# A change to a kernel

A Trainium2 kernel in Tile. Each change is traced through the code before it is run; then its result is given, and at the end why.

## The inputs

From the reference program:

~~~python
D_MODEL = 1024
BATCH = 1
SEQ = 256
DEPTH = 1
D_RNN = D_MODEL
RNN_BLOCKS = 8
RNN_BLOCK_W = D_RNN // RNN_BLOCKS
CONV_RNN = 4
RG_LRU_C = 8.0
DIFF_HEADS = 4
DIFF_HEAD_DIM = 64
DIFF_QK = DIFF_HEADS * 2 * DIFF_HEAD_DIM
DIFF_WIDTH = DIFF_HEADS * 2 * DIFF_HEAD_DIM
FOX_HEADS = 8
FOX_HEAD_DIM = 64
FOX_WIDTH = FOX_HEADS * FOX_HEAD_DIM
N_BUCKETS = 32
MAX_EXACT = N_BUCKETS // 2
MAX_DISTANCE = 128
Q_BLOCK = 128
D_FF = ((8 * D_MODEL // 3 + 127) // 128) * 128
CONV_FFN = 3
N_BRANCH = 3
EPS = 1e-6
IN_WIDTHS = (D_RNN, D_RNN, DIFF_QK, DIFF_QK, DIFF_WIDTH, FOX_WIDTH, FOX_WIDTH, FOX_WIDTH, FOX_HEADS, N_BRANCH * D_MODEL)
N_IN = int(sum(IN_WIDTHS))
IN_SPLITS = tuple(int(v) for v in np.cumsum(IN_WIDTHS)[:-1])
DEPTH_2 = 2
HEAD_DIM = 64
DIL_PATTERNS = ((128, 1), (512, 4), (2048, 16))
DIL_HEADS = 4
N_DIL_SUB = DIL_HEADS * len(DIL_PATTERNS)
DIL_QKV = N_DIL_SUB * HEAD_DIM
DIL_OUT = DIL_HEADS * HEAD_DIM
DIL_BLOCK = 64
WIN_HALF = 128
WIN_BLOCK = 128
def setup_inputs(seed=0):
    out = dict(first_inputs(seed))
    for name, value in second_inputs(seed + 1).items():
        if name != "x":
            out[name + "_2"] = value
    return out
def setup_inputs(seed=0):
    import zlib
    import numpy as np
    out = dict(_drawn_inputs(seed))
    spreads = {}
    factors = {'rg_b_r': 8.0,
     'rg_b_i': 8.0,
     'diff_lq1': 6.818,
     'diff_subln_g': 3.142,
     'gate_b': 5.478,
     'norm_mix_2': 2.96,
     'b_gate_2': 2.991,
     'sink_logit_2': 22.264,
     'norm_final_2': 7.691}
    for name, (base, spread) in spreads.items():
        noise = np.random.default_rng([zlib.crc32(name.encode()), seed]).standard_normal(out[name].shape)
        drawn = base * np.exp(spread * noise) if base else spread * noise
        out[name] = __import__('jax').numpy.asarray(drawn.astype(out[name].dtype))
    for name, factor in factors.items():
        out[name] = (out[name] * factor).astype(out[name].dtype)
    return out
~~~

## The kernel

This version passes the check below. Parts that the changes do not touch are left out, as marked.

~~~python
import math
from contextlib import ExitStack
import numpy as np
import concourse.bass as bass
import concourse.tile as tile
from concourse import mybir
from concourse._compat import with_exitstack
F32 = mybir.dt.float32
F32R = mybir.dt.float32r
AF = mybir.ActivationFunctionType
ALU = mybir.AluOpType
AX = mybir.AxisListType
PSUM = bass.MemoryType.PSUM
DRAM = bass.MemoryType.DRAM
P = 128
T = 256
D = 1024
KT = D // P
CH = 2048
NEG = -1.0e30
EPS = 1e-6
DFF_T = 22
def _places(widths):
    at, places = 0, {}
    for n, w in widths:
        places[n] = (at, w)
        at += w
    return places, at
PV, NPV = _places([("final_g", 8), ("norm_mix", 16), ("b_gate", 32), ("norm_ffn", 16), ("router", 512)])
P1, NP1 = _places([
    ("norm1_g", 8), ("conv_w", 32), ("conv_b", 8), ("b_r", 8), ("b_i", 8), ("rg_a", 8), ("subln", 1),
    ("gate_b", 24), ("norm2_g", 8), ("fconv_w", 132), ("fconv_b", 44), ("fox_b", 1), ("rel", 4), ("w_f", 64),
    ("cmask", 128), ("onehot", 384),
])
CV, NCV = _places([("ident", 128), ("ones_d", 1), ("ones_h", 1), ("slot", 32), ("sum4", 16)])
WIN_SLOPES = [2.0 ** (-8.0 * i / 16) for i in range(1, 17)]
DIL_SLOPES = [2.0 ** (-8.0 * i / 12) for i in range(1, 13)]
WIN_PAIRS = [(i, 4 + i) for i in range(4)] + [(8 + i, 12 + i) for i in range(4)]
R1, R2A, R2B, NSPLIT = 4, 5, 6, 3
ENDS = ((0, 512), (512, 256), (768, 256))
STOP = None
class _Stop(Exception):
    pass
class _Pool:
    def __init__(self, tc, **k):
        self.tc, self.k = tc, k
    def __enter__(self):
        self.p = self.tc.alloc_tile_pool(**self.k)
        return self.p
    def __exit__(self, *e):
        self.p.release()
@with_exitstack
def tile_net(ctx: ExitStack, tc: tile.TileContext, a, out, dbg=None):
    nc = tc.nc
    dbg = dbg or {}
    def dump(name, src):
        if name in dbg:
            nc.sync.dma_start(dbg[name], src)
        if STOP == name:
            raise _Stop
    cp = ctx.enter_context(_Pool(tc, name="const", bufs=1))
    hp = ctx.enter_context(_Pool(tc, name="act", bufs=1))
    qp = ctx.enter_context(_Pool(tc, name="work", bufs=1))
    sp = ctx.enter_context(_Pool(tc, name="split", bufs=NSPLIT))
    ring = ctx.enter_context(_Pool(tc, name="ring", bufs=R1, side="right"))
    x = hp.tile([P, KT, T], F32, name="x", tag="x")
    pv = cp.tile([P, NPV], F32, name="pv")
    cv = cp.tile([P, NCV], F32, name="cv")
    bc = cp.tile([P, 320], F32, name="bc")
    first = ring.tile([P, CH], F32, name="w", tag="w")
    p1 = None
    def start(pool):
        nonlocal p1
        p1 = pool.tile([P, NP1], F32, name="p1", tag="p1")
        vecs = P1["cmask"][0]
# ... lines 76 to 84 left out
    def vec(name, i=0, q0=0, q1=P):
        if name in PV:
            return pv[q0:q1, PV[name][0] + i : PV[name][0] + i + 1]
        return p1[q0:q1, P1[name][0] + i : P1[name][0] + i + 1]
    def con(name):
        at, w = CV[name]
        return cv[:, at : at + w]
    def one(name, q1=P):
        at, w = P1[name]
        return p1[:q1, at : at + w]
    ident = con("ident")
    eps = cp.tile([P, 1], F32, name="eps")
    nc.vector.memset(eps, EPS)
    def pairs(ps):
        return ps.rearrange("p (n t) -> p n t", n=2)
    turn = [0]
    def load(src):
        w = ring.tile([P, CH], F32, name="w", tag="w")
        nc.sync.dma_start(w, src)
        return w
    def split_w(sp, w, hf):
        s = slice(hf * 1024, hf * 1024 + 1024)
        wh = sp.tile([P, 1024], F32R, name="wh", tag="wh")
        wl = sp.tile([P, 1024], F32R, name="wl", tag="wl")
        nc.scalar.copy(wh, w[:, s])
        turn[0] += 1
        eng = nc.gpsimd if turn[0] % 2 == 0 else nc.vector
        eng.tensor_tensor(wl, w[:, s], wh.bitcast(F32), op=ALU.subtract)
        return wh, wl
    def mm3(ps, wh, wl, xh, xl, first, last):
        nc.tensor.matmul(ps, wh, xh, start=first, stop=False)
        nc.tensor.matmul(ps, wh, xl, start=False, stop=False)
        nc.tensor.matmul(ps, wl, xh, start=False, stop=last)
    def dense_tile(ps, wh, wl, h):
        for k in range(KT):
            b = slice(k * P, k * P + P)
            mm3(ps, wh[:, b], wl[:, b], h[0][:, k, :], h[1][:, k, :], k == 0, k == KT - 1)
    def dense_pair(ps, w, sp, h, begun=None):
        for n in range(2):
            wh, wl = begun if begun and n == 0 else split_w(sp, w, n)
            dense_tile(ps[:, n, :], wh, wl, h)
    def dense_tok(psA, psB, w, sp, h):
        hh, hl = h
        for hf in range(2):
            wh, wl = split_w(sp, w, hf)
            for t, ps in ((0, psA), (1, psB)):
                tk = slice(t * P, t * P + P)
                for kk in range(4):
                    k = hf * 4 + kk
                    b = slice(kk * 256, kk * 256 + 256)
                    mm3(ps, hh[:, k, tk], hl[:, k, tk], wh[:, b], wl[:, b], k == 0, k == KT - 1)
    def split_act(hi, lo, src):
        nc.scalar.copy(hi, src)
        nc.vector.tensor_tensor(lo, src, hi.bitcast(F32), op=ALU.subtract)
    def act_pair():
        return tuple(hp.tile([P, KT, T], F32R, name=f"H{c}", tag=f"H{c}") for c in "ab")
    def new_acc(name="acc"):
        return cp.tile([P, T], F32, name=name, tag=name, bufs=1)
    def square_in(acc, src, first, scale=1.0):
        if first:
            nc.scalar.activation(acc, src, AF.Square, scale=scale)
            return
        sq = cp.tile([P, T], F32, name="sq", tag="sq", bufs=2)
        nc.scalar.activation(sq, src, AF.Square, scale=scale)
        nc.vector.tensor_tensor(acc, acc, sq, op=ALU.add)
    def feed(h, k, gain):
        nc.scalar.activation(h[0][:, k, :], x[:, k, :], AF.Copy, scale=gain)
        nc.vector.scalar_tensor_tensor(
            h[1][:, k, :], x[:, k, :], gain, h[0][:, k, :].bitcast(F32), op0=ALU.mult, op1=ALU.subtract
        )
    def mean_tok(ps, o, acc):
        for t in range(2):
            nc.tensor.matmul(
                ps[:, o + t : o + t + 1], acc[:, t * P : t * P + P], con("ones_d"), start=True, stop=True
            )
    def over_sqrt(name, ms):
        r = cp.tile([P, 2], F32, name=name, tag=name, bufs=1)
        nc.scalar.activation(r, ms, AF.Sqrt, bias=eps)
        nc.vector.reciprocal(r, r)
        return r
    def rms_tok(acc, ps, name="rtok"):
        mean_tok(ps, 0, acc)
        return over_sqrt(name, ps[:, 0:2])
    def spread(ps, r, n=2):
        for t in range(n):
            nc.tensor.matmul(
                ps[:, t * P : t * P + P], r[:, t : t + 1].to_broadcast([P, P]), ident, start=True, stop=True
            )
    def rms_all(r, ps, name="rms"):
        spread(ps, r)
        R = cp.tile([P, T], F32, name=name, tag=name, bufs=1)
        nc.scalar.copy(R, ps[:, :T])
        return R
    def over_rms(dst, ps, R, n=2):
        nc.vector.tensor_tensor(dst, ps, R.unsqueeze(1).to_broadcast([P, n, T]), op=ALU.mult)
    def log1p_exp_neg_abs(tp, y, w, np_):
        def t(nm):
            return tp.tile([np_, w], F32, name=nm, tag=f"{nm}{w}", bufs=1)
# ... lines 183 to 195 left out
        return acc
    def gelu2(dst, u):
        nc.scalar.activation(dst, u, AF.Square, scale=math.sqrt(0.044715))
        nc.vector.scalar_tensor_tensor(dst, dst, 1.0, u, op0=ALU.add, op1=ALU.mult)
        nc.scalar.activation(dst, dst, AF.Tanh, scale=math.sqrt(2.0 / math.pi))
        nc.vector.scalar_tensor_tensor(dst, dst, 1.0, u, op0=ALU.add, op1=ALU.mult)
    def conv(dst, u, wname, bname, taps, stride, i):
        nc.scalar.activation(
            dst, u, AF.Identity, bias=vec(bname, i), scale=vec(wname, (taps - 1) * stride + i)
        )
        for s in range(1, taps):
            nc.vector.scalar_tensor_tensor(
                dst[:, s:], u[:, : T - s], vec(wname, (taps - 1 - s) * stride + i), dst[:, s:],
                op0=ALU.mult, op1=ALU.add,
            )
    def to_T(blocks, pp, dst):
        n = len(blocks)
        ps = pp.tile([P, 512], F32, name="ps_t", tag="t")
        for i, b in enumerate(blocks):
            nc.tensor.transpose(ps[:, i * P : i * P + P], b, ident)
        nc.scalar.copy(dst, ps[:, : n * P])
    def merge(M, i, tg, parts, tp, tags=("m0", "m1")):
        m0 = tp.tile([P, T], F32, name="m0", tag=tags[0], bufs=2)
        for b, ps in enumerate(parts):
            if b == 0:
                nc.vector.scalar_tensor_tensor(m0, tg[b], 1.0, ps, op0=ALU.add, op1=ALU.mult)
            else:
                m1 = tp.tile([P, T], F32, name="m1", tag=tags[1], bufs=2)
# ... lines 224 to 229 left out
    def first_block():
        with ExitStack() as es:
            def pool(name, bufs=1, **k):
                return es.enter_context(_Pool(tc, name=name, bufs=bufs, **k))
# ... lines 234 to 238 left out
            def psd():
                return pp.tile([P, 512], F32, name="ps_d", tag="d", bufs=3)
            def pss():
                return pp.tile([P, 512], F32, name="ps_s", tag="s", bufs=2)
            def psv():
                return pp.tile([P, 512], F32, name="ps_v", tag="v", bufs=1)
# ... lines 245 to 249 left out
            Y = yp.tile([P, 2, 16, T], F32R, name="Y", tag="Y")
            hb = rp.tile([P, 40], F32, name="hb", tag="hb")
# ... lines 252 to 254 left out
            Q = qp.tile([P, 6, 4, T], F32, name="Q", tag="Q")
# ... lines 256 to 258 left out
            nck = rp.tile([8, T], F32, name="nck", tag="nck")
            rms = rtok = None
            def decay():
# ... lines 262 to 266 left out
                with _Pool(tc, name="b1n", bufs=1) as tp:
                    wf = tp.tile([P, 2, 64], F32R, name="wf", tag="wf", bufs=1)
# ... lines 269 to 273 left out
                    fl = tp.tile([8, T], F32, name="fl", tag="fl", bufs=1)
# ... lines 275 to 279 left out
                    one8 = tp.tile([8, T], F32, name="one8", tag="one8", bufs=1)
                    nc.vector.memset(one8, 1.0)
                    nc.vector.tensor_tensor_scan(nck, one8, fl, 0.0, op0=ALU.mult, op1=ALU.add)
            def qk(dst, c0, mid=None):
                for i in range(2):
                    ps = pairs(psd())
                    if c0 + i == 0:
                        dense_pair(ps, first, sp, h, begun)
                    else:
                        dense_pair(ps, load(a["w_qk"][c0 + i]), sp, h)
                    if mid is not None and i == 0:
                        mid()
                    over_rms(dst[:, 2 * i : 2 * i + 2, :], ps, rms)
            def vv(dst, c0):
                for i in range(2):
                    psA, psB = psd(), psd()
                    dense_tok(psA[:, :T], psB[:, :T], load(a["w_v"][c0 + i]), sp, h)
                    for t, ps in ((0, psA), (1, psB)):
                        nc.scalar.activation(
                            dst[:, t, i * T : i * T + T], ps[:, :T], AF.Copy, scale=rtok[:, t : t + 1]
                        )
            qk(fq, 0, decay)
            with _Pool(tc, name="b1t", bufs=2, side="right", reuse_waits="tile") as tp:
                SEG = ((0, slice(0, 256)), (1, slice(256, 384)))
                def scores(qs, ks, kt):
                    pq = [pss(), pss()]
                    for qr, kr, o in ((slice(128, 256), slice(0, 256), 0), (slice(0, 128), slice(0, 128), 256)):
                        for c in range(2):
                            b = slice(64 * c, 64 * c + 64)
                            nc.tensor.matmul(
                                pq[c][:, o : o + kr.stop], qs[b, kt, qr], ks[b, kt, kr], start=True, stop=True
                            )
                    return pq
                def soft(z):
                    mx = tp.tile([P, 2, 2], F32, name="mx", tag="mx")
                    sm = tp.tile([P, 2, 2], F32, name="sm", tag="sm")
                    for t, s in SEG:
                        nc.vector.tensor_reduce(mx[:, t, :], z[:, :, s], axis=AX.X, op=ALU.max, negate=True)
                    for t, s in SEG:
                        for c in range(2):
                            nc.scalar.activation(
                                z[:, c, s], z[:, c, s], AF.Exp, bias=mx[:, t, c : c + 1], accum_out=sm[:, t, c : c + 1]
                            )
                    nc.vector.reciprocal(sm, sm)
                    return sm
                def blocks(zc):
                    return [zc[:, 256:384], zc[:, 0:128], zc[:, 128:256]]
                qk(fk, 2)
                vv(fv, 0)
                for j in range(4):
                    z = tp.tile([P, 2, 384], F32, name="z", tag="z")
                    pq = scores(fq, fk, j)
                    for c in range(2):
# ... lines 333 to 337 left out
                        cm = tp.tile([P, 384], F32, name="cm", tag="cm")
# ... lines 339 to 346 left out
                    for c in range(2):
                        for t, s in SEG:
                            nc.vector.tensor_scalar(z[:, c, s], z[:, c, s], rs[:, t, c : c + 1], None, op0=ALU.mult)
                        pt = tp.tile([P, 384], F32, name="pt", tag="pt")
# ... lines 351 to 361 left out
                lam = tp.tile([P, 4], F32, name="lam", tag="lam", bufs=1)
                lt = tp.tile([P, 64], F32, name="lt", tag="lt", bufs=1)
# ... lines 364 to 373 left out
                sg = tp.tile([P, 1], F32, name="sg", tag="sg", bufs=1)
                nc.vector.tensor_scalar(sg, vec("subln"), 1.0 - lam_init, None, op0=ALU.mult)
                scr = dp.tile([4, P, 384], F32, name="scr", tag="scr")
                for hd in range(4):
# ... lines 378 to 382 left out
                    rr = tp.tile([P, 384], F32, name="rr", tag="cm")
                    nc.vector.tensor_copy(rr, psr[:, :384])
                    nc.scalar.dma_start(scr[hd], rr)
                bias = tp.tile([P, 4, 384], F32, name="bias", tag="bias", bufs=1)
# ... lines 387 to 393 left out
                od = tp.tile([P, 4, T], F32, name="od", tag="od", bufs=1)
                orr = tp.tile([P, 8], F32, name="orr", tag="orr", bufs=1)
# ... lines 396 to 398 left out
                for hd in range(4):
                    z = tp.tile([P, 2, 384], F32, name="z", tag="z")
# ... lines 401 to 412 left out
                    pt = tp.tile([P, 384], F32, name="pt", tag="pt")
# ... lines 414 to 418 left out
                    sq = tp.tile([P, T], F32, name="osq", tag="osq", bufs=1)
# ... lines 420 to 436 left out
            with _Pool(tc, name="b1g", bufs=2, side="right", reuse_waits="tile") as gp:
                ca = rp.tile([P, 8], F32, name="ca", tag="ca", bufs=1)
                na = rp.tile([P, 8], F32, name="na", tag="na", bufs=1)
# ... lines 440 to 444 left out
                def rnn_tile(b):
                    q = b % 4
                    if q == 0:
                        for nm in ("ix", "ea", "vv", "gl"):
                            st[nm] = rp.tile([P, 4, T], F32, name=nm, tag=nm)
# ... lines 450 to 452 left out
                    u = rp.tile([P, 2, T], F32, name="u", tag="u", bufs=2)
                    over_rms(u, ps, rms)
                    gelu2(gl[:, q, :], u[:, 1, :])
                    xc = rp.tile([P, T], F32, name="xc", tag="xc", bufs=2)
                    conv(xc, u[:, 0, :], "conv_w", "conv_b", 4, 8, b)
                    rgw = rp.tile([P, 2, P], F32, name="rgw", tag="rgw", bufs=2)
# ... lines 459 to 471 left out
                    for i in range(0, 4, 2):
                        e2 = rp.tile([P, 2, T], F32, name="e2", tag="u", bufs=2)
# ... lines 474 to 485 left out
                def gate_tile(j):
                    i, jj = j % 3, j // 3
                    if i == 0:
                        tgs[jj] = gp.tile([P, 3, 2, T], F32, name="tg", tag=f"tg{jj}", bufs=1)
                    ps = pairs(psd())
                    dense_pair(ps, load(a["w_gate"][j]), sp, h)
                    tg = tgs[jj][:, i]
                    over_rms(tg, ps, rms)
                    for n in range(2):
                        c = 16 + 8 * i + 2 * jj + n
                        nc.scalar.activation(tg[:, n, :], tg[:, n, :], AF.Tanh, bias=hb[:, c : c + 1], scale=0.5)
# ... lines 497 to 499 left out
                M = qp.tile([P, 2, KT, T], F32R, name="M", tag="Q")
                for i in range(8):
                    w = load(a["w_br"][i])
                    pA, pB = psd(), psd()
                    outs = [pA[:, 0:T]] * 8 + [pA[:, T:]] * 4 + [pB[:, 0:T]] * 4
                    for hf in range(2):
                        wh, wl = split_w(sp, w, hf)
                        for kk in range(8):
                            k = hf * 8 + kk
                            bs = slice(kk * P, kk * P + P)
                            mm3(outs[k], wh[:, bs], wl[:, bs], Y[:, 0, k, :], Y[:, 1, k, :],
                                k in (0, 8, 12), k in (7, 11, 15))
# ... lines 512 to 514 left out
                for j in range(4):
                    add_out(a["w_out1"][j], j, sp, M, psd)
                    for k in (2 * j, 2 * j + 1):
                        square_in(acc, x[:, k, :], k == 0)
                        feed(h, k, vec("norm2_g", k))
                dump("x_mix", x)
            with _Pool(tc, name="b1f", bufs=2) as tp:
                Ah = yp.tile([P, DFF_T, T], F32R, name="Ah", tag="Y")
                Al = qp.tile([P, DFF_T, T], F32R, name="Al", tag="Q")
                for j in range(DFF_T):
                    ps = pairs(psd())
                    dense_pair(ps, load(a["w_up"][j]), sp, h)
                    if j == 0:
                        rms = rms_all(rms_tok(acc, psv()), psv())
                    up = tp.tile([P, 2, T], F32, name="up", tag="up")
                    over_rms(up, ps, rms)
                    u = tp.tile([P, 2, T], F32, name="u2", tag="u2")
                    for n in range(2):
                        conv(u[:, n, :], up[:, n, :], "fconv_w", "fconv_b", 3, 44, j + DFF_T * n)
                    gg = tp.tile([P, T], F32, name="fg", tag="fg")
# ... lines 535 to 539 left out
                gain = tp.tile([P, 8], F32, name="gain", tag="gain", bufs=1)
# ... lines 541 to 544 left out
                for c in range(11):
                    w = load(a["w_down1"][c])
                    for hf in range(2):
                        wh, wl = split_w(sp, w, hf)
                        for kk in range(8):
                            n, k = divmod(blk, DFF_T)
                            if k == 0:
                                ps = psd()
                            bs = slice(kk * P, kk * P + P)
                            mm3(ps[:, :T], wh[:, bs], wl[:, bs], Ah[:, k, :], Al[:, k, :], k == 0, k == DFF_T - 1)
                            if k == DFF_T - 1:
                                xo = tp.tile([P, T], F32, name="xo", tag="xo")
                                nc.vector.tensor_tensor(xo, ps[:, :T], x[:, n, :], op=ALU.add)
                                nc.scalar.copy(
                                    x[:, n, :].rearrange("p (r i) -> p r i", r=4), xo.rearrange(perm, r=4)
                                )
# ... lines 561 to 564 left out
        def stats(psv):
            ps = psv()
            mean_tok(ps, 0, acc)
            mean_tok(ps, 2, acc2)
            t1 = over_sqrt("rtok", ps[:, 0:2])
            ms = cp.tile([P, 2], F32, name="ms", tag="ms")
            nc.vector.tensor_tensor(ms, t1, ps[:, 2:4], op=ALU.mult)
            nc.vector.tensor_tensor(ms, ms, t1, op=ALU.mult)
            t2 = over_sqrt("rtok2", ms)
            nc.vector.tensor_tensor(t2, t2, t1, op=ALU.mult)
            r2 = rms_all(t2, psv(), "rms2")
            r1 = rms_all(t1, psv())
            def scale_x():
                for k in range(KT):
                    nc.vector.scalar_tensor_tensor(
                        x[:, k, :], x[:, k, :], vec("final_g", k), r1, op0=ALU.mult, op1=ALU.mult
                    )
                dump("x_b1", x)
            return r2, t2, scale_x
        return h, stats
    def add_out(src, j, sp, M, psd):
        w = load(src)
        for n in range(2):
            ps = psd()
            wh, wl = split_w(sp, w, n)
            dense_tile(ps[:, :T], wh, wl, (M[:, 0], M[:, 1]))
            nc.vector.tensor_tensor(x[:, 2 * j + n, :], ps[:, :T], x[:, 2 * j + n, :], op=ALU.add)
    def mixer(l, h, stats, w0=None):
        with ExitStack() as es:
            def pool(name, bufs=1, **k):
                return es.enter_context(_Pool(tc, name=f"m{l}{name}", bufs=bufs, reuse_waits="tile", **k))
            pp = pool("p", 2, space=PSUM)
            gates = es.enter_context(ExitStack())
            yp = gates.enter_context(_Pool(tc, name=f"m{l}y", bufs=1, reuse_waits="tile"))
            gp = gates.enter_context(_Pool(tc, name=f"m{l}g", bufs=1, reuse_waits="tile"))
            def psd():
                return pp.tile([P, 512], F32, name="ps_d", tag="d", bufs=3)
            def pss():
                return pp.tile([P, 512], F32, name="ps_s", tag="s", bufs=2)
            def psv():
                return pp.tile([P, 512], F32, name="ps_v", tag="v", bufs=1)
            att = es.enter_context(ExitStack())
            tp = att.enter_context(_Pool(tc, name=f"m{l}t", bufs=2, side="right", reuse_waits="tile"))
            far = tp.tile([P, 3, 512], F32, name="far", tag="far", bufs=1)
            hb = gp.tile([P, 16], F32, name="hb", tag="hb", bufs=1)
            at = PV["b_gate"][0] + 16 * l
            nc.vector.tensor_scalar(hb, pv[:, at : at + 16], 0.5, None, op0=ALU.mult)
            Y = yp.tile([P, 2, 10, T], F32R, name="Y", tag="Y")
            Q = qp.tile([P, 28, T], F32, name="Q", tag="Q")
            kw = tp.tile([P, 2, T], F32, name="kw", tag="kw", bufs=1)
            qw, vw = Q[:, 0:8], Q[:, 8:10]
            qa, ka = Q[:, 10:16], Q[:, 16:22]
            va = Q[:, 22:28].rearrange("p a t -> p (a t)").rearrange("p (t c) -> p t c", t=2)
            w1 = a["w_in2"]
            rms = rtok = after = None
            def qk(dst, c0, n, mid=False):
                nonlocal rms, rtok, after
                for i in range(n):
                    ps = pairs(psd())
                    dense_pair(ps, w0 if mid and w0 else load(w1[l, c0 + i]), sp, h)
                    if mid:
                        rms, rtok, after = stats(psv)
                    over_rms(dst[:, 2 * i : 2 * i + 2, :], ps, rms)
            def vv(dst, c0, n):
                for i in range(n):
                    psA, psB = psd(), psd()
                    dense_tok(psA[:, :T], psB[:, :T], load(w1[l, c0 + i]), sp, h)
                    for t, ps in ((0, psA), (1, psB)):
                        nc.scalar.activation(
                            dst[:, t, i * T : i * T + T], ps[:, :T], AF.Copy, scale=rtok[:, t : t + 1]
                        )
            qk(kw, 0, 1, True)
            vv(vw, 1, 1)
            nc.gpsimd.tensor_copy(far[:, 0, 0:1], rms[:, 0:1])
            nc.sync.dma_start(far, a["far"].rearrange("p (g k) -> p g k", g=3))
            if after:
                after()
            qk(qw, 2, 4)
            for j, pair in enumerate(WIN_PAIRS):
                z = tp.tile([P, 2, 512], F32, name="zw", tag="zw")
                kt = j // 4
                pq = [pss(), pss()]
                for t in range(2):
                    for c in range(2):
                        b = slice(64 * c, 64 * c + 64)
                        nc.tensor.matmul(
                            pq[c][:, t * T : t * T + T], qw[b, j, t * P : t * P + P], kw[b, kt, :],
                            start=True, stop=True,
                        )
                for c in range(2):
                    nc.vector.scalar_tensor_tensor(
                        z[:, c, :], far[:, 0], -8.0 * WIN_SLOPES[pair[c]], pq[c], op0=ALU.mult, op1=ALU.add
                    )
                mx = tp.tile([P, 4], F32, name="mx", tag="mx")
                sm = tp.tile([P, 4], F32, name="sm", tag="sm")
                es_ = tp.tile([P, 4], F32, name="es", tag="es")
                sk = bc[:, 256 + 32 * l + 4 * j : 256 + 32 * l + 4 * j + 4]
                zf = z.rearrange("p c (t k) -> p (c t) k", t=2)
                nc.vector.tensor_reduce(mx, zf, axis=AX.X, op=ALU.max)
                nc.vector.scalar_tensor_tensor(mx, mx, 0.125, sk, op0=ALU.mult, op1=ALU.max)
                nc.vector.tensor_tensor(es_, sk, mx, op=ALU.subtract)
                nc.vector.tensor_scalar(mx, mx, -1.0, None, op0=ALU.mult)
                nc.scalar.activation(es_, es_, AF.Exp)
# ... lines 668 to 672 left out
                nc.vector.reciprocal(sm, sm)
                po = psv()
                pts = []
                for c in range(2):
# ... lines 677 to 679 left out
                    pt = tp.tile([P, 512], F32, name="pt", tag="pt", bufs=3)
                    to_T([zf[:, 2 * c + t, k * P : k * P + P] for k in range(2) for t in range(2)], pp, pt)
                    pts.append(pt)
                for k in range(2):
                    for c in range(2):
                        kvh = pair[c] // 4
                        nc.tensor.matmul(
                            po[64 * c : 64 * c + 64, :T], vw[:, k, kvh * 64 : kvh * 64 + 64],
                            pts[c][:, k * T : k * T + T], start=k == 0, stop=k == 1,
                        )
                split_act(Y[:, 0, 2 + j], Y[:, 1, 2 + j], po[:, :T])
            dump(f"ob{l}", Y[:, :, 2:10].bitcast(F32))
            qk(qa, 6, 3)
            qk(ka, 9, 3)
            vv(va, 12, 3)
            for j in range(2):
                pts = []
                for c in range(2):
                    s = 2 * j + c
                    b = slice(64 * c, 64 * c + 64)
                    pt = tp.tile([P, 2, 4, P], F32, name="pd", tag="pd")
                    pts.append(pt)
                    for t in range(2):
                        tk = slice(t * P, t * P + P)
                        z = tp.tile([P, 512], F32, name="zd", tag="zd")
                        ps = pss()
                        parts = ((s, slice(0, T), slice(0, T)), (4 + s, slice(256, 384), tk), (8 + s, slice(384, 512), tk))
                        for n, o, kr in parts:
                            nc.tensor.matmul(ps[:, o], qa[b, n // 2, tk], ka[b, n // 2, kr], start=True, stop=True)
                        for n, o, kr in parts:
                            nc.vector.scalar_tensor_tensor(
                                z[:, o], far[:, 1 + t, o], -8.0 * DIL_SLOPES[n], ps[:, o], op0=ALU.mult, op1=ALU.add
                            )
                        mx = tp.tile([P, 1], F32, name="md", tag="md")
                        sm = tp.tile([P, 1], F32, name="sd", tag="sd")
# ... lines 715 to 719 left out
                        to_T([z[:, i * P : i * P + P] for i in range(4)], pp, pt[:, t].rearrange("p i q -> p (i q)"))
                po = psv()
                for c in range(2):
                    s = 2 * j + c
                    o = po[64 * c : 64 * c + 64, :]
                    for k in range(2):
                        nc.tensor.matmul(
                            o[:, :T], va[:, k, s * 64 : s * 64 + 64], pts[c][:, :, k, :], start=k == 0, stop=False
                        )
                    for i in range(2):
                        n = 4 + 4 * i + s
                        for t in range(2):
                            nc.tensor.matmul(
                                o[:, t * P : t * P + P], va[:, t, n * 64 : n * 64 + 64], pts[c][:, t, 2 + i, :],
                                start=False, stop=i + t == 2,
                            )
                split_act(Y[:, 0, j], Y[:, 1, j], po[:, :T])
            dump(f"oa{l}", Y[:, :, 0:2].bitcast(F32))
            att.close()
            r2a = late.enter_context(_Pool(tc, name=f"e{l}a", bufs=2 * R2A, side="right", reuse_waits="tile"))
            xl = Experts(l, r2a)
            xl.prefetch(R2A + 4)
            tg = gp.tile([P, 2, KT, T], F32, name="tg", tag="tg", bufs=1)
            for j in range(4):
                for i in range(2):
                    ps = pairs(psd())
                    dense_pair(ps, load(w1[l, 15 + 2 * j + i]), sp, h)
                    over_rms(tg[:, i, 2 * j : 2 * j + 2, :], ps, rms)
                    for k in (2 * j, 2 * j + 1):
                        nc.scalar.activation(
                            tg[:, i, k, :], tg[:, i, k, :], AF.Tanh, bias=hb[:, 8 * i + k : 8 * i + k + 1], scale=0.5
                        )
            M = qp.tile([P, 2, KT, T], F32R, name="M", tag="Q")
            blk = 0
            for i in range(8):
                ps = psd()
                for k in range(10):
                    if blk % 16 == 0:
                        w = load(a["w_br2"][l, blk // 16])
                    if blk % 8 == 0:
                        wh, wl = split_w(sp, w, blk // 8 % 2)
                    bs = slice((blk % 8) * P, (blk % 8) * P + P)
                    mm3(ps[:, 0:T] if k < 2 else ps[:, T:], wh[:, bs], wl[:, bs],
                        Y[:, 0, k, :], Y[:, 1, k, :], k in (0, 2), k in (1, 9))
                    blk += 1
                merge(M, i, [tg[:, 0, i, :], tg[:, 1, i, :]], [ps[:, 0:T], ps[:, T:]], gp)
            gates.close()
            xl.r2b = late.enter_context(_Pool(tc, name=f"e{l}b", bufs=R2B, reuse_waits="tile"))
            xl.prefetch(R2B)
            acc = new_acc()
            xg = hp.tile([P, KT, T], F32, name="xg", tag="Ha")
            at = PV["router"][0] + 256 * l
            pl = pss()
            for j in range(4):
                add_out(a["w_out2"][l, j], j, sp, M, psd)
                for k in (2 * j, 2 * j + 1):
                    nc.vector.tensor_scalar(xg[:, k, :], x[:, k, :], vec("norm_ffn", 8 * l + k), None, op0=ALU.mult)
                    square_in(acc, x[:, k, :], k == 0)
                if j == 2:
                    nc.scalar.activation(cp.tile([P, 1], F32, name="far1", tag="far1"), acc[:, 0:1], AF.Sqrt)
# ... lines 780 to 787 left out
            lp = cp.tile([P, T], F32, name="lp", tag="sq", bufs=2)
            nc.scalar.copy(lp, pl[:, :T])
            rt = rms_tok(acc, psv())
            pls = pss()
            for t in range(2):
                nc.tensor.matmul(
                    pls[:, 16 * t : 16 * t + 16], lp[:, t * P : t * P + P], con("sum4"), start=True, stop=True
                )
            lg = cp.tile([P, 2, 16], F32, name="lg", tag="lg")
            for t in range(2):
                nc.vector.tensor_scalar(
                    lg[:, t, :], pls[:, 16 * t : 16 * t + 16], rt[:, t : t + 1], None, op0=ALU.mult
                )
        return xl, xg, lg, rt
    class Experts:
        def __init__(self, l, r2a):
            self.l, self.r2a, self.r2b = l, r2a, None
            self.todo, self.have = [], []
            self.n = 0
            for g in range(4):
                for name in ("gate", "up", "down"):
                    if name == "down" and g == 3:
                        for c0, cn in ENDS:
                            for k0, kn in ((0, 4), (4, 4)) if cn == 512 else ((0, 8),) if c0 + cn < D else ((0, 4), (4, 2), (6, 2)):
                                self.todo += [(name, 4 * g + e, k0, kn, c0, cn) for e in range(4)]
                        continue
                    if name == "gate" and g == 0:
                        self.todo += [(name, e, k, 1, 0, D) for k in range(2) for e in range(4)]
                    for k0 in range(2 if name == "gate" and g == 0 else 0, KT, 2):
                        self.todo += [(name, 4 * g + e, k0, 2, 0, D) for e in range(4)]
            self.turns = ["a"] * R2A + ["b"] * R2B + ["r"] * R1 + ["s"] * NSPLIT
            self.turn = 4
        def load(self):
            name, e, k0, kn, c0, cn = self.todo[len(self.have)]
            src = a[f"w_expert_{name}"][self.l, e, k0 * P : (k0 + kn) * P, c0 : c0 + cn]
            if kn == 1:
                where = "a"
            else:
                where = self.turns[self.turn % len(self.turns)]
                self.turn += 1
            if where in "as":
                hf = max(1, kn // 2)
                w = []
                for i in range(kn // hf):
                    if where == "a":
                        t = self.r2a.tile([P, hf, cn], F32, name="wa", tag="w2")
                    else:
                        t = sp.tile([P, hf, cn], F32, name="ws", tag=("wh", "wl")[i])
                    nc.sync.dma_start(t, src[i * hf * P : (i + 1) * hf * P].rearrange("(k p) n -> p k n", p=P))
                    w += [t[:, k] for k in range(hf)]
            else:
                p, tag = {"r": (ring, "w"), "b": (self.r2b, "w3")}[where]
                t = p.tile([P, kn, cn], F32, name="we", tag=tag)
                nc.sync.dma_start(t, src.rearrange("(k p) n -> p k n", p=P))
                w = [t[:, k] for k in range(kn)]
            self.have.append(w)
        def prefetch(self, n):
            for _ in range(n):
                self.load()
        def take(self):
            i = self.n
            self.n += 4
            while len(self.have) < self.n:
                self.load()
            _, _, k0, kn, c0, cn = self.todo[i]
            return k0, kn, c0, cn, self.have[i : i + 4]
    def experts(l, last, xl, xg, lg, rt):
        nonlocal x
        with ExitStack() as es:
            pp = es.enter_context(_Pool(tc, name=f"e{l}p", bufs=1, space=PSUM, reuse_waits="tile"))
            W = qp.tile([P, 7, D], F32, name="W", tag="Q")
            xes = [W[:, i].rearrange("p (k s) -> p k s", k=KT) for i in (0, 1)]
            ths = [W[:, 2, 512 * i : 512 * i + 512] for i in (0, 1)]
            hT = W[:, 3].rearrange("p (k s) -> p k s", k=KT)
            SG = W[:, 3].rearrange("p (t e s) -> p t e s", t=2, e=16)
            ye = W[:, 4]
            wk, one, sel, pos = [W[:16, 4, T * i : T * i + T] for i in range(4)]
            S = W[:, 5].rearrange("p (t e s) -> p t e s", t=2, e=16)
            ng = W[:, 6]
            def small(name, p, n):
                return cp.tile([p, n], F32, name=name, tag=name)
            def bank(tag, bufs):
                return pp.tile([P, 512], F32, name=f"ps_{tag}", tag=tag, bufs=bufs)
# ... lines 871 to 898 left out
            pt_ = cp.tile([P, 2, 16], F32, name="ptk", tag="ptk")
# ... lines 900 to 907 left out
            ht = hp.tile([P, 2, D], F32, name="ht", tag="Hb")
# ... lines 909 to 916 left out
            if last:
# ... lines 918 to 924 left out
                xt = hp.tile([P, 2, D], F32, name="xt", tag="x")
# ... lines 926 to 932 left out
            XB = hp.tile([P, 2, 4, T], F32, name="XB", tag="Ha")
            SGT = XB[:, 0] if last else W[:, 6].rearrange("p (g t) -> p g t", g=4)
# ... lines 935 to 937 left out
            def gates_T():
                for q in range(2):
                    ps = bank("t", 1)
                    for i in range(4):
                        g, t = 2 * q + i // 2, i % 2
                        nc.tensor.transpose(ps[:, i * P : i * P + P], SGf[:, t, g * P : g * P + P], ident)
                    nc.scalar.copy(SGT[:, 2 * q : 2 * q + 2, :], ps.rearrange("p (g t) -> p g t", g=2))
            def grouped(lhs, banks, c_lo=0, c_n=D, ahead=None):
                done = 0
                while done < KT * c_n:
                    k0, kn, c0, cn, ws = xl.take()
                    for kk in range(kn):
                        if ahead and (k0 + kk) % 2 == 1:
                            ahead(k0 + kk + 1)
                        k = k0 + kk
                        for c in range(0, cn, 512):
                            n = min(512, cn)
                            for e in range(4):
                                nc.tensor.matmul(
                                    banks[(c0 + c - c_lo) // 512][32 * e : 32 * e + 32, :n],
                                    lhs[:, k, 32 * e : 32 * e + 32], ws[e][kk][:, c : c + n],
                                    start=k == 0, stop=k == KT - 1,
                                )
                    done += kn * cn
            def gather(g, k0):
                if k0 == KT:
                    return
                ps = bank("t", 1)
                for i in range(2):
                    k = k0 + i
                    for t in range(2):
                        nc.tensor.matmul(
                            ps[:, i * P : i * P + P], ht[:, t, k * P : k * P + P], Sf[:, t, g * P : g * P + P],
                            start=t == 0, stop=t == 1,
                        )
                nc.scalar.copy(xes[g % 2][:, k0 : k0 + 2, :], ps[:, :T].rearrange("p (k s) -> p k s", k=2))
            if not last:
                acc = new_acc()
                h = None
            ss = cp.tile([P, 2, len(ENDS)], F32, name="fss", tag="fss")
            def piece_out(g, i, c0, cn, E):
                s = slice(c0, c0 + cn)
                nc.vector.tensor_copy(ye[:, s], E[:, :cn])
                if not last:
                    for j in range(c0 // 256, (c0 + cn) // 256):
                        ps = bank("o", 1) if g < 3 else bank("g", 2)
                        for q in range(2):
                            f = 2 * j + q
                            nc.tensor.matmul(
                                ps[:, q * T : q * T + T], ye[:, f * P : f * P + P], SGT[:, g, :], start=True, stop=True
                            )
                        nc.vector.tensor_tensor(
                            x[:, 2 * j : 2 * j + 2, :], pairs(ps), x[:, 2 * j : 2 * j + 2, :], op=ALU.add
                        )
                        if g == 3:
# ... lines 993 to 996 left out
                for t in range(2):
                    ps = bank("o", 1) if g < 3 else bank("g", 2)
                    nc.tensor.matmul(ps[:, :cn], SGT[:, g, t * P : t * P + P], ye[:, s], start=True, stop=True)
                    nc.vector.tensor_tensor(xt[:, t, s], ps[:, :cn], xt[:, t, s], op=ALU.add)
                    if g == 3:
# ... lines 1002 to 1007 left out
            for g in range(4):
                xe = xes[g % 2]
                gather(g, 0)
                G = [bank("g", 2) for _ in range(2)]
# ... lines 1012 to 1014 left out
                U = [bank("u", 2) for _ in range(2)]
                grouped(xe, U)
                for n in range(2):
                    th = ths[n]
                    s = slice(512 * n, 512 * n + 512)
                    nc.scalar.activation(th, G[n], AF.Tanh, scale=0.5)
                    nc.vector.scalar_tensor_tensor(th, th, 1.0, G[n], op0=ALU.add, op1=ALU.mult)
                    nc.vector.scalar_tensor_tensor(hd[:, s], th, 0.5, U[n], op0=ALU.mult, op1=ALU.mult)
                    ps = bank("t", 1)
                    for i in range(4):
                        f = 4 * n + i
                        nc.tensor.transpose(ps[:, i * P : i * P + P], hd[:, f * P : f * P + P], ident)
                    nc.scalar.copy(hT[:, 4 * n : 4 * n + 4, :], ps.rearrange("p (k s) -> p k s", k=4))
                if g < 3:
                    E = [bank("e", 2) for _ in range(2)]
                    grouped(hT, E)
                    for n in range(2):
                        piece_out(g, n, 512 * n, 512, E[n])
                else:
                    if not last:
                        h = act_pair()
                    for i, (c0, cn) in enumerate(ENDS):
                        if not last and c0 + cn == D:
                            w0 = load(a["w_in2"][l + 1, 0])
                        E = bank("e", 2)
                        grouped(hT, [E], c0, cn)
                        piece_out(g, i, c0, cn, E)
            if not last:
                dump(f"x_moe{l}", x)
                def stats(psv):
                    rtok = rms_tok(acc, psv())
                    return rms_all(rtok, psv()), rtok, None
                return h, stats, w0
            rows = out[0].rearrange("(i r) f -> r i f", r=4)
            for t in range(2):
                fr = small(f"fr{t}", P, 1)
                nc.vector.tensor_reduce(fr, ss[:, t], axis=AX.X, op=ALU.add)
                nc.scalar.activation(fr, fr, AF.Sqrt, bias=eps, scale=1.0 / D)
                nc.vector.reciprocal(fr, fr)
                nc.vector.tensor_scalar(xt[:, t, :512], xt[:, t, :512], fr, None, op0=ALU.mult)
                nc.scalar.activation(xt[:, t, 512:], xt[:, t, 512:], AF.Copy, scale=fr)
                for r in range(2):
                    (nc.sync if t == 0 else nc.scalar).dma_start(rows[2 * t + r], xt[64 * r : 64 * r + 64, t, :])
    try:
        state = first_block()
# ... lines 1060 to 1064 left out
def _fm(w):
    m = w.shape[1] // 256
    return w.reshape(8, P, m, 2, P).transpose(2, 1, 3, 0, 4).reshape(m, P, CH)
def _tm(w):
    m = w.shape[1] // 256
    return w.reshape(8, P, m, 256).transpose(2, 1, 0, 3).reshape(m, P, CH)
def _flat(w):
    k, n = w.shape[0] // P, w.shape[1] // P
    b = w.reshape(k, P, n, P).transpose(2, 0, 1, 3).reshape(k * n // 16, 16, P, P)
    return b.transpose(0, 2, 1, 3).reshape(-1, P, CH)
def _cols(v):
    return v.reshape(-1, P).T
def _put(array, places, name, v):
    at, w = places[name]
    array[: v.shape[0], at : at + w] = v
def _constants():
# ... lines 1081 to 1085 left out
    _put(c, CV, "sum4", np.tile(np.eye(32, 16), (4, 1)))
# ... lines 1087 to 1089 left out
    def far(ok, d):
        return np.where(ok, d, 1e30)
# ... lines 1092 to 1101 left out
    for j in range(383):
        d = 255 - j
        if d < 0:
            oh[32, j] = 1
        else:
            b = d if d < 16 else min(31, 16 + int(
                np.float32(np.log(np.float32(d) / np.float32(16))) / np.float32(math.log(8.0)) * np.float32(16)
            ))
            oh[b, j] = 1
    return c, cmask, oh, np.concatenate(far_c, 1).astype(np.float32)
def _pack(i):
# ... lines 1113 to 1120 left out
    def put(name, v):
        _put(pv if name in PV else p1, PV if name in PV else P1, name, v)
    put("norm1_g", _cols(i["norm1_g"]))
    put("conv_w", _cols(i["rnn_conv_w"]))
# ... lines 1125 to 1158 left out
    gates = gt.reshape(D, 3, 4, 256).transpose(0, 2, 1, 3).reshape(D, 3072)
# ... lines 1160 to 1170 left out
        qa, ka, va, qw, kw, vw, gt = [w[:, s[n] : s[n + 1]] for n in range(7)]
        qw = qw.reshape(D, 16, 64)[:, order].reshape(D, D)
# ... lines 1173 to 1182 left out
def kernel(**inputs):
# ... lines 1184 to 1189 left out
    for name, v in packed.items():
        v = np.ascontiguousarray(v)
        arrays[f"in_{name}_dram"] = v
        args[name] = nc.dram_tensor(f"in_{name}_dram", v.shape, mybir.dt.from_np(v.dtype), kind="ExternalInput").ap()
    out = nc.dram_tensor("out_0_dram", (1, T, D), F32, kind="ExternalOutput").ap()
# ... lines 1195 to 1199 left out
~~~

## The check

Each version is built for the chip and then run in the instruction-level simulator with its race detector on. The run must end, and the outputs must be finite and agree with the reference within bounds. A version can fail by a data race, a semaphore race, a deadlock, NaN or inf, wrong values, a read of memory that it has not written, or a refusal by the build. The simulator fills memory that was never written with NaN and refuses most reads of bytes that still belong to an earlier tile. Tile gives a tile its slot at its first write; tiles of one tag take their slots in the order in which the code first writes them, while other ready work may be reordered; a deadlock over slots is found when the kernel is built.

## Change 1, to the kernel above

~~~diff
--- before.py
+++ after.py
@@ -36,7 +36,7 @@
 WIN_SLOPES = [2.0 ** (-8.0 * i / 16) for i in range(1, 17)]
 DIL_SLOPES = [2.0 ** (-8.0 * i / 12) for i in range(1, 13)]
 WIN_PAIRS = [(i, 4 + i) for i in range(4)] + [(8 + i, 12 + i) for i in range(4)]
-R1, R2A, R2B, NSPLIT = 4, 5, 6, 3
+R1, R2A, R2B, NSPLIT = 3, 6, 6, 3
 ENDS = ((0, 512), (512, 256), (768, 256))
 STOP = None
 class _Stop(Exception):
~~~

### Trace

1. The diff has one hunk, the line of pool depths.
   - `R1` goes from 4 to 3, so `ring` (tag `w`, [128, 2048] F32, 8 KiB a slot) loses one slot.
   - `R2A` goes from 5 to 6, so the pool `e{l}a` (tag `w2`, `bufs=2 * R2A`) has 12 slots instead of 10, `xl.prefetch(R2A + 4)` loads 10 items instead of 9, and `self.turns` becomes 6 a, 6 b, 3 r, 3 s.

2. Space. A `w2` tile holds `hf * cn` floats, at most 1024, which is 4 KiB. The pool grows from 40 to 48 KiB and the ring shrinks from 32 to 24 KiB. Both lie on the right side, so while both are open the sum stays 72 KiB. Elsewhere the ring only shrinks. No space refusal follows.

3. Does the prefetch fit the twelve `w2` slots? Items 0 to 7 have `kn == 1` and take one `w2` slot each, 8 in all. `self.turn = 4` then sends items 8 and 9 to turns 4 and 5, both "a", with two tiles each. That makes 8 + 4 = 12, exactly full. `xl.prefetch(R2B)` covers turns 6 to 11, the six b slots. This closes.

4. Do ordinary loads survive three ring slots? In the printed lines `dense_pair`, `dense_tok`, `add_out` and the `w_br` loop hold one ring tile at a time, and each is consumed before the next load is needed. Three slots suffice there.

5. Rotation in `Experts`. For item i ≥ 8 the turn is i − 4, modulo 18. Positions are a 0–5, b 6–11, r 12–14, s 15–17. After prefetching, 16 items are held; `take` loads only `while len(have) < self.n`, so each later take loads exactly its own four. First such take: items 16–19, positions 12–15, r r r s. Three ring slots hold the three r tiles, and nothing else is in the ring. It closes for that trip. A middle trip: items 88–91 have turns 84–87, positions 12–15, the same set.

6. Last trips for l = 0. Item totals: group 0 has 20 + 16 + 16 = 52, groups 1 and 2 add 96 for 148, and group 3 gate and up add 32 for 180. The down pieces add 8 (to 188), 4 (to 192) and 12 (to 204). The last piece, c0 = 768, is therefore items 192–203, turns 188–199, positions 8–11, then 12–15, then 16, 17, 0, 1.

7. Before that piece, `if not last and c0 + cn == D: w0 = load(a["w_in2"][l + 1, 0])` writes a tile into the same ring. It is read only by the next mixer's `dense_pair(ps, w0 if mid and w0 else load(...), sp, h)`. Items 192–195 are all b. Items 196–198 are r, r, r and 199 is s. The ring then needs `w0` + 3 = 4 slots and has 3. With the old depths, item 195 was r and 196–198 were r; item 195 is finished by the preceding take, so `w0` + 3 fitted four slots exactly.

8. Can item 196 leave before 198 arrives? In `grouped` the loops run `kk`, then `e`. This take is (4, 2): k = 4 for e = 0..3, then k = 5. Item 196 is last read at k = 5, e = 0, after k = 4, e = 2, which needs item 198. All eight matmuls write one bank, `E`. If TensorE's accesses to the bank keep code order, 198 waits for 196's release and 196's last matmul waits for 198. A scheduler that separated the 32-partition slices could issue k = 5, e = 0 early; that leaves some doubt.

9. Can `w0` leave early? Its split needs a `wh` slot, and `NSPLIT` is 3. Items 199, 200 and 201 are all s and write `wh` first in code order. They are read by k = 4, 5 and k = 6, 7 matmuls into the same bank, which stand behind the blocked one. So `w0` stays, unless the same reordering occurs.

10. Races: the added slots get their waits from Tile like the old ones, and no read moves to unwritten bytes. Values and shapes do not change.

11. Weighing: the only fault is the ring cycle in the last down piece of layer 0, with `w0` and three r items over three slots. Under bank order it closes on itself and would be found when the kernel is built. The forecast is a deadlock, with reordering of matmuls across slices as the remaining escape.

Verdict before the run: it deadlocks (chance of passing: 14 in 100).

### Result

The version deadlocked.

~~~text
DeadlockException: Deadlock detected!
Tile we_10560 (needed by I-10561, InstDMACopy from kernel.py::841) is waiting for a slot of tag 'w' of pool 'ring' (bufs=3); all of that tag's slots are held by w_10529, we_10556, we_10558.
Tile wh_10635 (needed by I-10637, InstTensorCopy from kernel.py::109) is waiting for a slot of tag 'wh' (without tag= or offset=, a tile's tag is its name) of pool 'split' (bufs=3); all of that tag's slots are held by ws_10562, ws_10574, ws_10578.
If the tiles on a line above must be live at the same time, raise bufs= for their tag or give some of them another tag.
  line 1195, in kernel: with _tile.TileContext(nc) as tc:
~~~

## Trying a fix

Steps 7 to 9 found it. `w_10529` is `w0`; `we_10556` and `we_10558` are items 196 and 197, and `we_10560` is 198. `wh_10635` is likely `w0`'s split, behind items 199 to 201. A repair must write `w0` after these items, keeping both depths.

~~~diff
--- before.py
+++ after.py
@@ -1035,8 +1035,8 @@
                         h = act_pair()
                     for i, (c0, cn) in enumerate(ENDS):
+                        E = bank("e", 2)
+                        grouped(hT, [E], c0, cn)
                         if not last and c0 + cn == D:
                             w0 = load(a["w_in2"][l + 1, 0])
-                        E = bank("e", 2)
-                        grouped(hT, [E], c0, cn)
                         piece_out(g, i, c0, cn, E)
             if not last:
~~~

Items 196 to 198 now fill the three ring slots alone, and `w0` follows when 196 is released by its k = 5 matmuls. Items 200 to 203 need two `wh` and two `wl` slots and four `w2` slots, and come before `w0`. No later item of this layer waits behind it. Bytes and values are unchanged, and other takes need at most three r, three s and eight `w2` tiles. Left-out lines and layer 1 remain a small risk. Chance of passing: 92 in 100.

The patched version passed the check.

The run confirms the reordering and keeps `R1 = 3` and `R2A = 6`; the patched version was not run on a chip. The patch cures the fault for the check. It gives up loading `w0` ahead of the last piece's items. "A repair must write `w0` after these items" is too strong as a rule: where 8 KiB more fits, a tag of its own for `w0` would also take it out of the count; here that does not fit beside the open pools.

## Why change 1 failed

The rule that decides the case comes from the check and the message: tiles of one tag are first written in code order, and a slot stays held until its readers are done. An early tile therefore counts against the group loaded after it. In the starting kernel the same `w0` line stood ahead of the last piece, protected by the fourth `ring` slot.

On a chip. The build stops while the instructions are being ordered, so no program exists and nothing reaches a chip.

On a chip. The build stops while the instructions are being ordered, so no program exists and nothing reaches a chip.

The trace in hindsight. The forecast was right. Step 7 decided it by setting `w0` and three r tiles against three slots; step 9 supplied the second half, the `wh` slots held by s items. Steps 2, 3 and 6 hold on a recount. The deadlock settles the doubt of steps 8 and 9: no reordering of matmuls across the 32-partition slices freed a slot. That order was an assumption in the trace; Tile gives two TensorE accesses to one bank of one tile no more than queue order, and the message does not say what kept the matmuls in code order. The patched version moved only the `w0` load and passed, so no second fault stood behind this one in the check.

To carry over. When a pool's depth is cut, look for a tile loaded early into that pool for a later phase, and count it together with every tile that one interleaved matmul group needs at once, in each rotation phase up to the last trip. Then follow what the early tile's own reader needs, since its slots may be held by the same group.
